# Start-up loads moved between DMA queues, decay set-up hoisted ahead of the first norm, and one weight split taken earlier in the retention loop

A Trainium2 kernel in raw Bass, reviewed for correctness before it was run.

## The reference

~~~python
import math
import jax, jax.numpy as jnp
from jax import lax
import numpy as np
D_MODEL = 1024
BATCH = 1
SEQ = 256
DEPTH = 2
DEC_BATCH = 1
DEC_SEQ = 512
PAST_LEN = 128
GRID_W = 64
N_MIXERS = 2
N_RET_LAYERS = (DEPTH + 1) // 2
N_NA_LAYERS = DEPTH // 2
RET_HEADS = 4
RET_QK_DIM = D_MODEL // RET_HEADS
RET_V_DIM = 2 * D_MODEL // RET_HEADS
RET_CHUNK = 128
ROPE_THETA = 10000.0
NA_HEADS = 16
NA_HEAD_DIM = D_MODEL // NA_HEADS
NA_MAX_ROWS = 8
NA_WIN_COLS = 16
NA_Q_COLS = 16
NA_BAND_COLS = 32
N_EXPERTS = 16
EC_CAPACITY = 2
D_FF_EXPERT = D_MODEL
PLE_DIM = 256
NORM_EPS = 1e-6
kernel_name = "hybrid_retention_natten_ec_encoder"
F32 = jnp.float32
def rms_norm(x, g):
    xf = x.astype(F32)
    y = xf * lax.rsqrt(jnp.mean(xf * xf, axis=-1, keepdims=True) + NORM_EPS)
    return (y * g.astype(F32)).astype(x.dtype)
def rope(x):
    S, d = x.shape[-2], x.shape[-1]
    inv = ROPE_THETA ** (-jnp.arange(0, d, 2, dtype=F32) / d)
    ang = jnp.arange(S, dtype=F32)[:, None] * inv[None, :]
    cos, sin = jnp.cos(ang), jnp.sin(ang)
    xf = x.astype(F32)
    x1, x2 = xf[..., : d // 2], xf[..., d // 2:]
    return jnp.concatenate([x1 * cos - x2 * sin, x1 * sin + x2 * cos], axis=-1).astype(x.dtype)
def causal_retention_chunks(q, k, v, log_g, strict):
    B, H, S, dk = q.shape
    dv = v.shape[-1]
    C = RET_CHUNK
    NC = S // C
    def chunks(t):
        return jnp.moveaxis(t.reshape(B, H, NC, C, t.shape[-1]), 2, 0)
    pos = jnp.arange(C, dtype=F32)
    diff = pos[:, None] - pos[None, :]
    mask = (diff > 0) if strict else (diff >= 0)
    decay = jnp.where(mask, jnp.exp(jnp.where(mask, diff, 0.0)[None] * log_g[:, None, None]), 0.0)
    q_decay = jnp.exp((pos + 1.0)[None, :] * log_g[:, None])[:, :, None]
    k_decay = jnp.exp((C - 1.0 - pos)[None, :] * log_g[:, None])[:, :, None]
    chunk_decay = jnp.exp(C * log_g)[:, None, None]
    def step(state, qkv):
        qc, kc, vc = qkv
        scores = jnp.einsum('bhid,bhjd->bhij', qc, kc) * decay
        inner = jnp.einsum('bhij,bhjv->bhiv', scores, vc)
        cross = jnp.einsum('bhid,bhdv->bhiv', qc * q_decay, state)
        new_state = state * chunk_decay + jnp.einsum('bhjd,bhjv->bhdv', kc * k_decay, vc)
        return new_state, inner + cross
    state0 = jnp.zeros((B, H, dk, dv), F32)
    _, out = lax.scan(step, state0, (chunks(q), chunks(k), chunks(v)))
    return jnp.moveaxis(out, 0, 2).reshape(B, H, S, dv)
def retention_mixer(h, w_in, decay_logit, gn_w, w_out):
    B, S, _ = h.shape
    proj = h @ w_in
    q, k, v, g = jnp.split(proj, [D_MODEL, 2 * D_MODEL, 4 * D_MODEL], axis=-1)
    def heads(t, d):
        return t.reshape(B, S, RET_HEADS, d).transpose(0, 2, 1, 3)
    q = rope(heads(q, RET_QK_DIM)).astype(F32)
    k = rope(heads(k, RET_QK_DIM)).astype(F32) * (RET_QK_DIM ** -0.5)
    v = heads(v, RET_V_DIM).astype(F32)
    log_g = jax.nn.log_sigmoid(decay_logit.astype(F32))
    fwd = causal_retention_chunks(q, k, v, log_g[0], False)
    def flip(t):
        return jnp.flip(t, axis=2)
    bwd = flip(causal_retention_chunks(flip(q), flip(k), flip(v), log_g[1], True))
    o = fwd + bwd
    mu = jnp.mean(o, axis=-1, keepdims=True)
    var = jnp.mean(jnp.square(o - mu), axis=-1, keepdims=True)
    o = (o - mu) * lax.rsqrt(var + NORM_EPS)
    o = o.transpose(0, 2, 1, 3).reshape(B, S, 2 * D_MODEL) * gn_w.astype(F32)
    out = (jax.nn.silu(g.astype(F32)) * o).astype(h.dtype)
    return out @ w_out
def neighbourhood_attention(h, w_in, rpb, w_out):
    B, S, _ = h.shape
    rows = S // GRID_W
    kr = min(NA_MAX_ROWS, rows)
    qkv = (h @ w_in).reshape(B, rows, GRID_W, 3, NA_HEADS, NA_HEAD_DIM).transpose(3, 0, 4, 1, 2, 5)
    q = qkv[0] * (NA_HEAD_DIM ** -0.5)
    k, v = qkv[1], qkv[2]
    n_cb = GRID_W // NA_Q_COLS
    c0 = np.arange(n_cb) * NA_Q_COLS
    band_start = np.clip(c0 - NA_WIN_COLS // 2, 0, GRID_W - NA_BAND_COLS)
    band_cols = band_start[:, None] + np.arange(NA_BAND_COLS)
    q_cols = c0[:, None] + np.arange(NA_Q_COLS)
    win_start = np.clip(q_cols - NA_WIN_COLS // 2, 0, GRID_W - NA_WIN_COLS)
    kcol = band_cols[:, None, :]
    col_valid = (kcol >= win_start[..., None]) & (kcol < win_start[..., None] + NA_WIN_COLS)
    dc_idx = np.clip(kcol - q_cols[..., None] + NA_WIN_COLS - 1, 0, 2 * NA_WIN_COLS - 2)
    mask_add = jnp.where(jnp.asarray(col_valid), 0.0, -1e30).astype(F32)[:, :, None, :]
    rpb_cols = rpb[:, :, dc_idx]
    def row_block(r):
        rs = jnp.clip(r - kr // 2, 0, rows - kr)
        k_rows = lax.dynamic_slice_in_dim(k, rs, kr, axis=2)[:, :, :, band_cols]
        v_rows = lax.dynamic_slice_in_dim(v, rs, kr, axis=2)[:, :, :, band_cols]
        q_r = lax.dynamic_index_in_dim(q, r, axis=2, keepdims=False).reshape(B, NA_HEADS, n_cb, NA_Q_COLS, NA_HEAD_DIM)
        dr_idx = rs + jnp.arange(kr) - r + NA_MAX_ROWS - 1
        bias = jnp.take(rpb_cols, dr_idx, axis=1).transpose(0, 2, 3, 1, 4).astype(F32) + mask_add
        s = jnp.einsum('bhnid,bhanjd->bhniaj', q_r, k_rows).astype(F32) + bias
        p = jax.nn.softmax(s.reshape(B, NA_HEADS, n_cb, NA_Q_COLS, kr * NA_BAND_COLS), axis=-1)
        p = p.reshape(s.shape).astype(v.dtype)
        o = jnp.einsum('bhniaj,bhanjd->bhnid', p, v_rows)
        return o.reshape(B, NA_HEADS, GRID_W, NA_HEAD_DIM)
    out = lax.map(row_block, jnp.arange(rows))
    out = out.transpose(1, 0, 3, 2, 4).reshape(B, S, D_MODEL)
    return out @ w_out
def expert_choice_moe(h, router_w, w_gate, w_up, w_down):
    B, S, D = h.shape
    n_tok = B * S
    cap = EC_CAPACITY * n_tok // N_EXPERTS
    xt = h.reshape(n_tok, D)
    aff = jax.nn.softmax((xt @ router_w).astype(F32), axis=-1)
    gates, idx = lax.top_k(aff.T, cap)
    xe = xt[idx]
    hid = jax.nn.silu(jnp.einsum('ecd,edf->ecf', xe, w_gate)) * jnp.einsum('ecd,edf->ecf', xe, w_up)
    ye = jnp.einsum('ecf,efd->ecd', hid, w_down) * gates[..., None].astype(h.dtype)
    y = jnp.zeros((n_tok, D), h.dtype).at[idx.reshape(-1)].add(ye.reshape(-1, D))
    return y.reshape(B, S, D)
def per_layer_embedding(h, p_i, norm_g, w_up, w_gate):
    gate = jax.nn.sigmoid((rms_norm(h, norm_g) @ w_gate).astype(F32))
    return ((p_i @ w_up).astype(F32) * gate).astype(h.dtype)
def trunk(x, p, ret_w_in, ret_decay_logit, ret_gn_w, ret_w_out, na_w_in, na_rpb, na_w_out,
          mix_norm, ffn_norm, ple_norm, router_w, exp_w_gate, exp_w_up, exp_w_down,
          ple_w_up, ple_w_gate, final_norm):
    h = x
    for i in range(DEPTH):
        hn = rms_norm(h, mix_norm[i])
        j = i // N_MIXERS
        if i % N_MIXERS == 0:
            h = h + retention_mixer(hn, ret_w_in[j], ret_decay_logit[j], ret_gn_w[j], ret_w_out[j])
        else:
            h = h + neighbourhood_attention(hn, na_w_in[j], na_rpb[j], na_w_out[j])
        h = h + expert_choice_moe(rms_norm(h, ffn_norm[i]), router_w[i], exp_w_gate[i], exp_w_up[i], exp_w_down[i])
        h = h + per_layer_embedding(h, p[i], ple_norm[i], ple_w_up[i], ple_w_gate[i])
    return rms_norm(h, final_norm)
def setup_inputs(seed: int = 0) -> dict:
    key = jax.random.key(seed)
    ks = jax.random.split(key, 24)
    def nrm(k, shape, scale):
        return jax.random.normal(k, shape, F32) * scale
    def gain(k, shape):
        return 1.0 + 0.05 * jax.random.normal(k, shape, F32)
    D = D_MODEL
    base_logit = jnp.asarray(np.log(2.0 ** (5 + np.arange(RET_HEADS)) - 1.0), F32)
    return {
        "x_prompt": nrm(ks[0], (BATCH, SEQ, D), 1.0),
        "x_sample": nrm(ks[1], (DEC_BATCH, DEC_SEQ, D), 1.0),
        "p_prompt": nrm(ks[2], (DEPTH, BATCH, SEQ, PLE_DIM), 1.0),
        "p_sample": nrm(ks[3], (DEPTH, DEC_BATCH, DEC_SEQ, PLE_DIM), 1.0),
        "ret_w_in": nrm(ks[4], (N_RET_LAYERS, D, 6 * D), D ** -0.5),
        "ret_decay_logit": base_logit[None, None, :] + nrm(ks[5], (N_RET_LAYERS, 2, RET_HEADS), 0.1),
        "ret_gn_w": gain(ks[6], (N_RET_LAYERS, 2 * D)),
        "ret_w_out": nrm(ks[7], (N_RET_LAYERS, 2 * D, D), (2 * D) ** -0.5),
        "na_w_in": nrm(ks[8], (N_NA_LAYERS, D, 3 * D), D ** -0.5),
        "na_rpb": nrm(ks[9], (N_NA_LAYERS, NA_HEADS, 2 * NA_MAX_ROWS - 1, 2 * NA_WIN_COLS - 1), 0.1),
        "na_w_out": nrm(ks[10], (N_NA_LAYERS, D, D), D ** -0.5),
        "mix_norm": gain(ks[11], (DEPTH, D)),
        "ffn_norm": gain(ks[12], (DEPTH, D)),
        "ple_norm": gain(ks[13], (DEPTH, D)),
        "router_w": nrm(ks[14], (DEPTH, D, N_EXPERTS), D ** -0.5),
        "exp_w_gate": nrm(ks[15], (DEPTH, N_EXPERTS, D, D_FF_EXPERT), D ** -0.5),
        "exp_w_up": nrm(ks[16], (DEPTH, N_EXPERTS, D, D_FF_EXPERT), D ** -0.5),
        "exp_w_down": nrm(ks[17], (DEPTH, N_EXPERTS, D_FF_EXPERT, D), D_FF_EXPERT ** -0.5),
        "ple_w_up": nrm(ks[18], (DEPTH, PLE_DIM, D), PLE_DIM ** -0.5),
        "ple_w_gate": nrm(ks[19], (DEPTH, D, D), D ** -0.5),
        "final_norm": gain(ks[20], (D,)),
    }
def reference(x_prompt, x_sample, p_prompt, p_sample, ret_w_in, ret_decay_logit, ret_gn_w, ret_w_out,
              na_w_in, na_rpb, na_w_out, mix_norm, ffn_norm, ple_norm, router_w, exp_w_gate, exp_w_up,
              exp_w_down, ple_w_up, ple_w_gate, final_norm):
    y_prompt = trunk(x_prompt, p_prompt, ret_w_in, ret_decay_logit, ret_gn_w, ret_w_out, na_w_in, na_rpb,
                     na_w_out, mix_norm, ffn_norm, ple_norm, router_w, exp_w_gate, exp_w_up, exp_w_down,
                     ple_w_up, ple_w_gate, final_norm)
    y_sample = trunk(x_sample, p_sample, ret_w_in, ret_decay_logit, ret_gn_w, ret_w_out, na_w_in, na_rpb,
                     na_w_out, mix_norm, ffn_norm, ple_norm, router_w, exp_w_gate, exp_w_up, exp_w_down,
                     ple_w_up, ple_w_gate, final_norm)
    return (y_prompt, y_sample)
_drawn_inputs = setup_inputs
def setup_inputs(seed=0):
    import zlib
    import numpy as np
    out = dict(_drawn_inputs(seed))
    spreads = {}
    factors = {'na_rpb': 3.38, 'ple_norm': 3.877}
    for name, (base, spread) in spreads.items():
        noise = np.random.default_rng([zlib.crc32(name.encode()), seed]).standard_normal(out[name].shape)
        drawn = base * np.exp(spread * noise) if base else spread * noise
        out[name] = __import__('jax').numpy.asarray(drawn.astype(out[name].dtype))
    for name, factor in factors.items():
        out[name] = (out[name] * factor).astype(out[name].dtype)
    return out
~~~

## The kernel before

This version passed the check below.

Parts that the change does not touch are left out, as marked.

~~~python
from contextlib import ExitStack
import numpy as np
import concourse.bass as bass
from concourse import mybir
ALU = mybir.AluOpType
ACT = mybir.ActivationFunctionType
AX_X = mybir.AxisListType.X
F32 = mybir.dt.float32
F32R = mybir.dt.float32r
BF16 = mybir.dt.bfloat16
U32 = mybir.dt.uint32
P = 128
D = 1024
DT = D // P
SEQ_P, SEQ_S = 256, 512
TOK = SEQ_P + SEQ_S
TT = TOK // P
GROUPS = [(0, SEQ_P), (SEQ_P, SEQ_S)]
HALF = 512
EPS = 1e-6
RET_HEADS, RET_DK, RET_DV = 4, 256, 512
STRIP = SEQ_S + SEQ_S - P
STRIP0 = SEQ_S - P
GRID_W = 64
NA_HEADS, NA_DH = 16, 64
QUAD = 4
QUADS = NA_HEADS // QUAD
ROWS_P, ROWS_S = SEQ_P // GRID_W, SEQ_S // GRID_W
COLS_P, COLS_S = P // ROWS_P, P // ROWS_S
NA_WIN = 16
RPB_A, RPB_B = 15, 31
RPB_PAD = 64
WIDE_S, WIDE_P = 3 * COLS_S, 3 * COLS_P
A_P = 2 * ROWS_P - 1
A0_P = RPB_A // 2 - (ROWS_P - 1)
EXPERTS = 16
CAP_P, CAP_S = 2 * SEQ_P // EXPERTS, 2 * SEQ_S // EXPERTS
CAP = CAP_P + CAP_S
PLE = 256
MASKED = -1e30
MOE_USES = ["g0", "u0", "g1", "u1", "y0", "y1"]
NA_KEYS = [(0, 2, 0), (0, 2, 256), (2, 2, 512), (2, 3, 768), (3, 3, 768), (4, 2, 1152)]
MASK_W = 1408
# ... lines 44 to 90 left out
NA_STEPS = TT * QUAD + 4
NA_DENSE = {2 * f + half: (("qk", f), (half,)) for f in range(4) for half in range(2)}
NA_DENSE.update({8: (("v", 2), (0, 1)), 9: (("v", 3), (0, 1)), 10: (("v", 4), (0,)), 11: (("v", 4), (1,)),
                 12: (("v", 5), (0,)), 13: (("v", 5), (1,))})
NA_NEXT = [("nqk", f) for f in range(4)] + [("nv", t) for t in range(2)]
NA_DENSE.update({15 + 2 * k + half: (key, (half,)) for k, key in enumerate(NA_NEXT) for half in range(2)})
NA_SPLITS = [((0, 1, 2, 3), ("s", 0)), ((4, 5, 6, 6), ("qk", 1)), ((8, 9, 10, 11), ("qk", 3)),
# ... lines 98 to 139 left out
def build(nc, x_prompt, x_sample, p_prompt, p_sample, ret_w_in, ret_decay_logit, ret_gn_w, ret_w_out,
          na_w_in, na_rpb_padded, na_w_out, mix_norm, ffn_norm, ple_norm, router_w, exp_w_gate, exp_w_up,
          exp_w_down, ple_w_up, ple_w_gate, final_norm, rope_cos, rope_sin, row_minus_col, col_mask,
          y_prompt, y_sample):
    ctx = ExitStack()
    with ctx:
        def sb(name, shape, dt=F32):
            return ctx.enter_context(nc.sbuf_tensor(name, shape, dt))
        def sem(name):
            return ctx.enter_context(nc.semaphore(name))
        rows_normed = [nc.dram_tensor(f"rows_normed{l}", [TOK, D], F32, kind="Internal").ap() for l in range(2)]
        rows_summed = [nc.dram_tensor(f"rows_summed{l}", [TOK, D], F32, kind="Internal").ap() for l in range(2)]
        bias_s = nc.dram_tensor("bias_s", [COLS_S, NA_HEADS, RPB_A, WIDE_S], F32, kind="Internal").ap()
        bias_p = nc.dram_tensor("bias_p", [COLS_P, NA_HEADS, A_P, WIDE_P], F32, kind="Internal").ap()
        KB = 1024
# ... lines 155 to 166 left out
        bias = put("bias", [P, QUAD, 8 * WIDE_S + 4 * WIDE_P], 176)
        cos_t = put("cos_t", [P, SEQ_S], 188)
        sin_t = put("sin_t", [P, SEQ_S], 190)
        gain = put("gain", [P, 2, D], 192)
        r_qk = put("r_qk", [P, 4, SEQ_S], 48)
        r_v = put("r_v", [P, 4, RET_DV], 56)
        r_s = put("r_s", [P, 4, SEQ_S], 64)
        r_ot = [put(f"r_ot{k}", [P, 4, SEQ_S], 72 + 8 * k, F32R) for k in range(2)]
        r_diff = put("r_diff", [P, STRIP], 88)
        r_strip = put("r_strip", [P, STRIP], 91.5)
        rw = put("rw", [P, 2, DT, EXPERTS], 95)
        lgt = put("lgt", [P, 8, 8], 184)
        r_tmp = put("r_tmp", [P, 4, 512], 176)
        r_og = [put(f"r_og{t}", [P, 512], kb) for t, kb in enumerate((184, 186, 192, 194))]
# ... lines 181 to 203 left out
        ident16 = sb("ident16", [P, P], BF16)
        mask = sb("mask", [P, MASK_W], BF16)
        rw_parts = [sb(f"rw_parts{k}", [P, 2, DT, EXPERTS], F32R) for k in range(2)]
        sumsq = sb("sumsq", [P, 8])
# ... lines 208 to 226 left out
        bank = [ctx.enter_context(nc.psum_tensor(f"bank{b}", [P, HALF], F32)) for b in range(8)]
# ... lines 228 to 278 left out
            if phase[0] != "n" or phase == "naout":
                goes_on.add(phase, [(c, 0) for c, (_, end) in enumerate(chunks[kind]) if end is None], passes)
        plan_chunks("ret", "ret", RET_HEADS)
        plan_chunks("ple0", "ple")
        plan_chunks("na0", "na0")
        plan_chunks("na", "na", QUADS - 1)
        plan_chunks("nal", "nal")
        plan_chunks("naout", "naout")
        plan_chunks("ple1", "ple")
        bank_full = [sem(f"bank_full{b}") for b in range(8)]
        bank_free = [sem(f"bank_free{b}") for b in range(8)]
        slot_full = [sem(f"slot_full{s}") for s in range(6)]
        raw_full = [sem(f"raw_full{b}") for b in range(2)]
        part_h, part_l = sem("part_h"), sem("part_l")
        part_used = sem("part_used")
        norm_hi = [sem(f"norm_hi{n}") for n in range(6)]
        rw_h, rw_l = sem("rw_h"), sem("rw_l")
        ret_th, ple_th, na_th = sem("ret_th"), [sem(f"ple_th{l}") for l in range(2)], sem("na_th")
        na_tl = sem("na_tl")
        dve_step, pool_step = sem("dve_step"), sem("pool_step")
        held = sem("held")
        x_in = [sem(f"x_in{g}") for g in range(2)]
        diff_in = sem("diff_in")
        const_in, bias_table, gn_in, ident_set = sem("const_in"), sem("bias_table"), sem("gn_in"), sem("ident_set")
        gain_in = [sem(f"gain_in{b}") for b in range(2)]
        norm_sq = [sem(f"norm_sq{n}") for n in range(7)]
        norm_rs = [sem(f"norm_rs{n}") for n in range(7)]
        norm_rows = [sem(f"norm_rows{n}") for n in range(7)]
        rows_out = [sem(f"rows_out{l}") for l in range(2)]
        final_out = [sem(f"final_out{b}") for b in range(2)]
        decay_abs, decay_exp = sem("decay_abs"), sem("decay_exp")
        strip_arg, strip_set = sem("strip_arg"), sem("strip_set")
        ret_rot = sem("ret_rot")
        ret_var, ret_rstd, ret_og = sem("ret_var"), sem("ret_rstd"), sem("ret_og")
        moe_exp = [sem(f"moe_exp{l}") for l in range(2)]
        moe_aff = [sem(f"moe_aff{l}") for l in range(2)]
        moe_top = [sem(f"moe_top{l}") for l in range(2)]
        moe_rows = [sem(f"moe_rows{l}") for l in range(2)]
        moe_wh = [sem(f"moe_wh{l}") for l in range(2)]
        moe_wl = [sem(f"moe_wl{l}") for l in range(2)]
        moe_wused = [sem(f"moe_wused{l}") for l in range(2)]
        moe_th = [sem(f"moe_th{l}") for l in range(2)]
        moe_added = [sem(f"moe_added{l}") for l in range(2)]
        moe_y_free = [sem(f"moe_y_free{l}") for l in range(2)]
        resid_saved = [sem(f"resid_saved{l}") for l in range(2)]
# ... lines 324 to 386 left out
        def natural_rows(src_p, src_s, tiles):
            return [(src_p.rearrange("(t p) d -> p t d", p=P), tiles[:, 0:2, :]),
                    (src_s.rearrange("(t p) d -> p t d", p=P), tiles[:, 2:TT, :])]
        def grid_rows(src_p, src_s, tiles):
            out = []
            for r in range(ROWS_P):
                out.append((src_p[r * GRID_W:(r + 1) * GRID_W, :].rearrange("(t c) d -> c t d", c=COLS_P),
                            tiles[r * COLS_P:(r + 1) * COLS_P, 0:2, :]))
            for r in range(ROWS_S):
                out.append((src_s[r * GRID_W:(r + 1) * GRID_W, :].rearrange("(t c) d -> c t d", c=COLS_S),
                            tiles[r * COLS_S:(r + 1) * COLS_S, 2:TT, :]))
            return out
        def normed(n, t):
            return xn_all[:, t, :] if n in (1, 4) else xn[:, t % 2, :]
        def row_pairs(pairs):
            n = 1 if len(pairs) == 2 else ROWS_P
            return [(int(k >= n), pair) for k, pair in enumerate(pairs)]
        def row_dmas(order):
            return ROWS_P + ROWS_S if order else 2
        block = ctx.enter_context(nc.Block())
        @block.sync
        def _(sp):
            sp.dma_start(resid[:, 0:2, :], x_prompt[0].rearrange("(t p) d -> p t d", p=P)).then_inc(x_in[0], 16)
            sp.dma_start(resid[:, 2:TT, :], x_sample[0].rearrange("(t p) d -> p t d", p=P)).then_inc(x_in[1], 16)
            def block_of(w, t0, nt, first, n):
                return w.rearrange("(t p) f -> p t f", p=P)[:, bass.ds(t0, nt), bass.ds(first, n)]
            def chunk(phase, c, *srcs):
                b = buffer_of(phase, c)
                nt, n = srcs[0].shape[1], srcs[0].shape[2]
                dst = raw[:, b, 0:nt * n * len(srcs)].rearrange("p (t f) -> p t f", t=nt)
                for k, src in enumerate(srcs):
                    sp.dma_start(dst[:, :, k * n:(k + 1) * n], src).then_inc(raw_full[b], 16)
            def ret_chunk(c, h):
                w = ret_w_in[0]
                k, half = c % 8 // 2, c % 2
                if k == 0:
                    return [block_of(w, 4 * half, 4, h * 256 + j * D, 256) for j in range(2)]
                if k < 3:
                    return [block_of(w, 4 * half, 4, h * 512 + 2 * k * D, 512)]
                return [block_of(ret_w_out[0], h * 4, 4, half * HALF, HALF)]
            for c in range(len(chunks["ret"])):
                if c >= 2:
                    raw_free(sp, "ret", c - 2, 0)
                chunk("ret", c, *ret_chunk(c, 0))
            with sp.Fori(1, RET_HEADS) as h:
                for c in range(len(chunks["ret"])):
                    raw_free(sp, "ret", (c - 2) % 16, h if c >= 2 else h - 1)
                    chunk("ret", c, *ret_chunk(c, h))
            def shifted(first, n_a, wide):
                v = na_rpb_padded[bass.ds(first, 64)]
                return bass.AP(tensor=v.tensor, offset=v.offset,
                               ap=[[RPB_A * RPB_B, NA_HEADS], [RPB_B, n_a], [1, wide]])
            with sp.Fori(0, COLS_S) as c:
                sp.dma_start(bias_s[c], shifted(RPB_PAD + NA_WIN - 1 - COLS_S - c, RPB_A, WIDE_S))\
                    .then_inc(bias_table, 16)
            with sp.Fori(0, COLS_P) as c:
                sp.dma_start(bias_p[c], shifted(RPB_PAD + A0_P * RPB_B + NA_WIN - 1 - COLS_P - c, A_P, WIDE_P))\
                    .then_inc(bias_table, 16)
            def slot_view(s):
                return wt[:, s, :].rearrange("p (t f) -> p t f", t=DT)
            def moe_loads(l, *before):
                order = [(2 * f + k, w, f) for f in range(2) for k, w in enumerate((exp_w_gate, exp_w_up))]
                order += [(4 + f, exp_w_down, f) for f in range(2)]
                matmuls_done(sp, *before)
# ... lines 451 to 494 left out
                    else:
                        raw_free(sp, phase, c - 2, i)
                    chunk(phase, c, src)
            na_chunks(0, "na", 0, lambda c: raw_free(sp, "na0", 2 + c))
            with sp.Fori(1, QUADS - 1) as q:
                na_chunks(q, "na", q, lambda c: raw_free(sp, "na", 4 + c, q - 1))
            na_chunks(QUADS - 1, "nal", 0, lambda c: raw_free(sp, "na", 4 + c, QUADS - 2))
            for c in range(4):
                if c < 2:
                    raw_free(sp, "nal", c)
                else:
                    raw_free(sp, "naout", c - 2)
                chunk("naout", c, block_of(na_w_out[0], 4 * (c % 2), 4, c // 2 * HALF, HALF))
            moe_loads(1, "naout", ("out", TT - 1, 1), 0)
            ple_loads(1, 0)
        @block.gpsimd
        def _(pool):
            chain = Chain(pool, pool_step)
            gains = [mix_norm[0], ffn_norm[0], ple_norm[0], mix_norm[1], ffn_norm[1], ple_norm[1], final_norm]
            def load_gain(n):
                pool.dma_start(gain[:, n % 2, :], gains[n].rearrange("(a d) -> a d", a=1).broadcast_to([P, D]))\
                    .then_inc(gain_in[n % 2], 16)
            load_gain(0)
            for m in (ident, ident16):
                chain.link(nc.gpsimd.memset(m[:], 0.0))
                nc.gpsimd.affine_select(out=m[:], in_=m[:], compare_op=ALU.not_equal, fill=1.0, base=0,
                                        pattern=[[-1, P]], channel_multiplier=1).then_inc(ident_set, 1)
            chain.link(nc.gpsimd.memset(minus_half[:], -0.5))
            pool.wait_ge(x_in[1], 16)
            pool.dma_start(lgt[:, 0, :], ret_decay_logit.rearrange("a b h -> a (b h)").broadcast_to([P, 8]))\
                .then_inc(diff_in, 16)
            pool.dma_start(r_diff[:, :], row_minus_col).then_inc(diff_in, 16)
            pool.dma_start(cos_t[:], rope_cos).then_inc(const_in, 16)
            pool.dma_start(sin_t[:], rope_sin).then_inc(const_in, 16)
            load_gain(1)
            pool.dma_start(mask[:], col_mask.bitcast(BF16)).then_inc(const_in, 16)
            pool.dma_start(rw[:, :, :, :].rearrange("p l t e -> p (l t) e"),
                           router_w.rearrange("l (t p) e -> p (l t) e", p=P)).then_inc(const_in, 16)
            def rsqrt(src, scale, dst, t):
                chain.link(nc.gpsimd.tensor_scalar(meansq[:, t:t + 1], src, scale, EPS, ALU.mult, ALU.add))
                return nc.gpsimd.tensor_tensor(dst, meansq[:, t:t + 1], minus_half[:, 0:1], ALU.pow)
            def norm(n, l=None, order=0):
                for t in range(TT):
                    pool.wait_ge(norm_sq[n], t + 1)
                    rsqrt(sumsq[:, t:t + 1], 1.0 / D, rstd[:, t:t + 1], t).then_inc(norm_rs[n], 1)
                if l is not None:
                    rows = grid_rows if order else natural_rows
                    for dram, src, ready, done in ((rows_summed[l], resid, norm_sq[n], resid_saved[l]),
                                                   (rows_normed[l], xn_all, norm_rows[n], rows_out[l])):
                        pool.wait_ge(ready, TT)
                        for d, tiles in rows(dram[0:SEQ_P, :], dram[SEQ_P:TOK, :], src):
                            pool.dma_start(d, tiles).then_inc(done, 16)
                if 1 <= n < 6 and l is None:
                    load_gain(n + 1)
            def mixture(l, order):
                pool.wait_ge(resid_saved[l], 16 * row_dmas(order))
                pool.wait_ge(rows_out[l], 16 * row_dmas(order))
                drained(pool, f"route{l}", "idx")
                load_gain(3 * l + 2)
                def gather(e):
                    chain.link(nc.gpsimd.tensor_copy(idx_in[:], idx_t[:, bass.ds(e, 1)]))
# ... lines 556 to 588 left out
            matmuls_done(pool, "norm0", ("t", TT - 1, 1))
            pool.dma_start(r_gn[:, :], ret_gn_w.broadcast_to([P, 2 * D])).then_inc(gn_in, 16)
            with pool.Fori(0, RET_HEADS) as h:
                chain.enter(h, TT)
# ... lines 593 to 620 left out
        def _(act):
# ... lines 622 to 625 left out
                    drained(act, "ret", ("out", 1, 3, 1), RET_HEADS - 1)
                elif n in (2, 5):
                    g = int(t >= 2)
                    act.wait_ge(resid_in[n // 3][g], 16 * ((ROWS_P, ROWS_S)[g] if n == 2 else 1))
                elif n in (3, 6):
                    act.wait_ge(ple_add[n // 3 - 1], TT + t + 1)
                else:
                    drained(act, "naout", ("out", t, 1))
            def norm(n, l=None):
                for t in range(TT + 1):
                    if t < TT:
                        resid_wait(n, t)
                        if t >= 2 and n < 6 and l is None:
                            matmuls_done(act, f"norm{n}", ("t", t - 2, 1))
                        if t >= 2 and n == 6:
                            act.wait_ge(final_out[t % 2], 16 * (t // 2))
                        nc.scalar.activation(normed(n, t), resid[:, t, :], ACT.Square,
                                             accum_out=sumsq[:, t:t + 1]).then_inc(norm_sq[n], 1)
                    for c in range(2 if t and n < 6 else 0):
                        b, _ = filled(act, f"norm{n}", ("t", t - 1, c))
                        nc.scalar.copy(xt[0][:, 4 * c:4 * c + 4, (t - 1) * P:t * P],
                                       b[:, :].rearrange("p (f n) -> p f n", f=4)).then_inc(norm_hi[n], 1)
            norm(0)
            act.wait_ge(decay_abs, 1)
            nc.scalar.activation(lgt[:, 2, :], lgt[:, 1, :], ACT.Exp, scale=-1.0).then_inc(decay_exp, 1)
            with act.Fori(0, RET_HEADS) as h:
                for g, (_, n) in enumerate(GROUPS):
                    nt = n // P
                    def split(k):
                        c = 8 * g + k
                        if c >= 2:
                            part_free(act, "ret", "ret", c - 2, h)
                        else:
                            part_free(act, "ret", "ret", c + 14, h, before=1)
                        high_of_chunk(act, "ret", c, h)
                    for k in range(5):
                        split(k)
                    if g == 0:
                        act.wait_ge(strip_arg, h + 1)
                        nc.scalar.activation(r_strip[:, :], r_strip[:, :], ACT.Exp).then_inc(strip_set, 1)
                    for t in range(nt):
                        b, done = filled(act, "ret", ("v", g, t), h)
                        nc.scalar.copy(r_v[:, t, :], b[:, :]).then_inc(done, 1)
                    split(5)
                    split(6)
                    def transposed(t):
                        b, _ = filled(act, "ret", ("tr", g, t), h)
                        nc.scalar.copy(r_ot[0][:, :, t * P:(t + 1) * P],
                                       b[:, :].rearrange("p (f n) -> p f n", f=4)).then_inc(ret_th, 1)
                    for t in range(nt):
                        b, done = filled(act, "ret", ("g", g, t), h)
                        nc.scalar.activation(r_tmp[:, t, :], b[:, :], ACT.Silu).then_inc(done, 1)
                        if t:
                            transposed(t - 1)
                    transposed(nt - 1)
                    split(7)
            act.wait_ge(const_in, 4 * 16)
            nc.scalar.copy(rw_parts[0][:], rw[:]).then_inc(rw_h, 1)
            def mixture(l):
                for k, (a, w) in enumerate(((0, 512), (512, 256))):
                    b, done = filled(act, f"route{l}", f"lt{k}")
                    nc.scalar.copy(m_lt[l][:, a:a + w], b[0:EXPERTS, 0:w]).then_inc(done, 1)
                drained(act, f"route{l}", "logit")
                nc.scalar.activation(m_lg[l][:], m_lg[l][:], ACT.Exp).then_inc(moe_exp[l], 1)
                def high(phase, key, i, dst, c):
                    b, _ = filled(act, phase, key, i)
                    nc.scalar.copy(dst[:, 4 * c:4 * c + 4, :],
                                   b[:, 0:4 * CAP].rearrange("p (f n) -> p f n", f=4)).then_inc(moe_th[l], 1)
                def split(c, n, before=None):
                    if c % 2 == 0:
                        s, first, per, _ = slot.get(f"moe{l}", c // 2, n)
                        act.wait_ge(slot_full[s], at(16 * first, 16 * per, n))
                    if before is not None:
                        parts_free(act, l, *before)
                    nc.scalar.copy(w_parts[:, c % 3, 0, :], wt[:, c // 2, c % 2 * 2048:c % 2 * 2048 + 2048])\
                        .then_inc(moe_wh[l], 1)
                def expert(phase, e, n):
                    def silu(f):
                        b, done = filled(act, phase, f"g{f}", e)
                        nc.scalar.activation(m_silu[:, f, :], b[0:CAP, :], ACT.Silu).then_inc(done, 1)
                    def splits(a, z):
                        for c in range(a, z):
                            split(c, n, (c, phase, e) if phase[0] == "m" else (c, phase, EXPERTS - 1))
                    splits(3, 4)
                    silu(0)
                    splits(4, 8)
                    silu(1)
                    splits(8, 10)
                    high(phase, "h0", e, m_hidt[0], 0)
                    if phase[0] == "m":
                        for c in range(2):
                            high(phase, f"x{c}", e, m_xt[0], c)
                    high(phase, "h1", e, m_hidt[0], 1)
                    splits(10, 12)
                    if phase[0] == "m":
                        for c in range(3):
# ... lines 722 to 820 left out
        def _(pe):
# ... lines 822 to 1011 left out
            def attention(phase, q, i):
                for u in range(NA_STEPS):
# ... lines 1014 to 1021 left out
                    if score:
# ... lines 1023 to 1025 left out
                        a = h % 2 * NA_DH
                        nc.tensor.matmul(b[:, 0:nk * P], ident16[:, :], mask[:, m0:m0 + nk * P], start=True, stop=False)
                        nc.tensor.matmul(b[:, 0:nk * P], n_qk[a:a + NA_DH, h // 2, t * P:(t + 1) * P],
                                         n_qk[a:a + NA_DH, 2 + h // 2, k0 * P:(k0 + nk) * P],
# ... lines 1030 to 1055 left out
            with pe.Fori(0, QUADS - 1) as q:
                attention("na", q, q)
            attention("nal", QUADS - 1, 0)
            for c in range(4):
                f, half = c // 2, c % 2
                parts = chunk_parts("naout", c)
                for t in range(TT):
                    if c == 0:
                        pe.wait_ge(na_tl, t + 1)
                    part_products(parts, lambda k, n, j: xt[k][:, 4 * half + j, t * P:(t + 1) * P], "naout",
                                  [("out", t, f)], 4, None, half == 0, half == 1,
                                  done=part_used if t == TT - 1 else None)
            norm(4)
            mixture(1)
            embedding_inputs(1)
            norm(5)
            embedding(1)
        @block.vector
        def _(dve):
            chain = Chain(dve, dve_step)
            v = nc.vector
            def norm(n):
                dve.wait_ge(gain_in[n % 2], 16 * (n // 2 + 1))
                for t in range(TT + 1):
                    if t < TT:
                        dve.wait_ge(norm_rs[n], t + 1)
                        v.scalar_tensor_tensor(out=normed(n, t), in0=resid[:, t, :], scalar=rstd[:, t:t + 1],
                                               in1=gain[:, n % 2, :], op0=ALU.mult, op1=ALU.mult)\
                            .then_inc(norm_rows[n], 1)
                    for c in range(2 if t and n < 6 else 0):
                        b, done = filled(dve, f"norm{n}", ("t", t - 1, c))
                        dve.wait_ge(norm_hi[n], 2 * (t - 1) + c + 1)
                        at_tile = (slice(None), slice(4 * c, 4 * c + 4), slice((t - 1) * P, t * P))
                        v.tensor_tensor(xt[1][at_tile], b[:, :].rearrange("p (f n) -> p f n", f=4),
                                        xt[0][at_tile].bitcast(F32), ALU.subtract).then_inc(done, 1)
            norm(0)
            dve.wait_ge(diff_in, 2 * 16)
            x, ax, y, s, s2, p = (lgt[:, k, :] for k in range(6))
            chain.link(v.tensor_scalar(ax, x, -1.0, None, ALU.mult))
            v.tensor_tensor(ax, ax, x, ALU.max).then_inc(decay_abs, 1)
            dve.wait_ge(decay_exp, 1)
            chain.link(v.tensor_scalar(s2, y, 2.0, None, ALU.add))
            chain.link(v.reciprocal(p, s2))
            chain.link(v.tensor_tensor(s, p, y, ALU.mult))
            chain.link(v.tensor_tensor(s2, s, s, ALU.mult))
            chain.link(v.tensor_scalar(p, s2, 1.0 / 19, None, ALU.mult))
            for k in range(17, 1, -2):
                chain.link(v.scalar_tensor_tensor(out=p, in0=p, scalar=1.0 / k, in1=s2, op0=ALU.add, op1=ALU.mult))
            chain.link(v.scalar_tensor_tensor(out=p, in0=p, scalar=1.0, in1=s, op0=ALU.add, op1=ALU.mult))
            chain.link(v.tensor_scalar(s, x, 0.0, None, ALU.min))
            chain.link(v.scalar_tensor_tensor(out=lg[:], in0=p, scalar=-2.0, in1=s, op0=ALU.mult, op1=ALU.add))
            dve.wait_ge(gn_in, 16)
            dve.wait_ge(const_in, 4 * 16)
            with dve.Fori(0, RET_HEADS) as h:
                chain.enter(h, 2 + 2 * 6 + TT)
                for g, (first, n) in enumerate(GROUPS):
                    nt = n // P
                    def splits(a, z):
                        for c in range(a, z):
                            low_of_chunk(dve, "ret", 8 * g + c, h)
                    splits(0, 4)
                    if g == 0:
                        flat = r_tmp[:, :, :].rearrange("p f n -> p (f n)")
                        a, b2 = flat[:, 0:STRIP], flat[:, STRIP:2 * STRIP]
                        chain.link(v.tensor_scalar(a, r_diff[:, :], 0.0, lg[:, bass.ds(h, 1)], ALU.max, ALU.mult))
                        chain.link(v.tensor_scalar(b2, r_diff[:, :], 0.0, lg[:, bass.ds(h + RET_HEADS, 1)],
                                                   ALU.min, ALU.mult))
                        v.tensor_tensor(r_strip[:, :], a, b2, ALU.subtract).then_inc(strip_arg, 1)
                        dve.wait_ge(strip_arg, h + 1)
                    for j in range(2):
                        t0, t1, t2, t3 = (r_tmp[:, k, 0:n] for k in range(4))
                        b, done = filled(dve, "ret", ("qk", g, 2 * j), h)
                        chain.link(v.tensor_tensor(t0, b[:, 0:n], cos_t[:, 0:n], ALU.mult))
                        v.tensor_tensor(t2, b[:, 0:n], sin_t[:, 0:n], ALU.mult).then_inc(done, 1)
                        b, done = filled(dve, "ret", ("qk", g, 2 * j + 1), h)
                        chain.link(v.tensor_tensor(t1, b[:, 0:n], sin_t[:, 0:n], ALU.mult))
                        v.tensor_tensor(t3, b[:, 0:n], cos_t[:, 0:n], ALU.mult).then_inc(done, 1)
                        chain.link(v.tensor_tensor(r_qk[:, 2 * j, 0:n], t0, t1, ALU.subtract))
                        drained(dve, "ret", ("qk", g, 2 * j + 1), h)
                        v.tensor_tensor(r_qk[:, 2 * j + 1, 0:n], t2, t3, ALU.add).then_inc(ret_rot, 1)
                        dve.wait_ge(ret_rot, at(2 * g + j + 1, 4, h))
                    splits(4, 6)
                    if g == 0:
                        dve.wait_ge(strip_set, h + 1)
# ... lines 1140 to 1144 left out
                    for t in range(nt):
# ... lines 1146 to 1154 left out
                        if t == 0:
                            splits(6, 7)
                    def transposed(t):
                        b, done = filled(dve, "ret", ("tr", g, t), h)
                        dve.wait_ge(ret_th, at(first // P + t + 1, TT, h))
                        s_t = slice(t * P, (t + 1) * P)
                        v.tensor_tensor(r_ot[1][:, :, s_t], b[:, :].rearrange("p (f n) -> p f n", f=4),
                                        r_ot[0][:, :, s_t].bitcast(F32), ALU.subtract).then_inc(done, 1)
                    for t in range(nt):
                        k = first // P + t
                        drained(dve, "ret", ("o", g, t), h)
                        drained(dve, "ret", ("g", g, t), h)
                        dve.wait_ge(ret_rstd, at(k + 1, TT, h))
                        v.scalar_tensor_tensor(out=r_og[t][:, :], in0=r_og[t][:, :], scalar=mvr[:, k:k + 1],
                                               in1=r_tmp[:, t, :], op0=ALU.mult, op1=ALU.mult).then_inc(ret_og, 1)
                        if t:
                            transposed(t - 1)
                    transposed(nt - 1)
                    splits(7, 8)
                    for f in range(2):
                        for t in range(nt):
                            b, done = filled(dve, "ret", ("out", g, t, f), h)
                            r = resid[:, first // P + t, f * HALF:(f + 1) * HALF]
                            v.tensor_tensor(r, r, b[:, :], ALU.add).then_inc(done, 1)
                chain.leave(RET_HEADS)
            dve.wait_ge(rw_h, 1)
            v.tensor_tensor(rw_parts[1][:].rearrange("p l t e -> p (l t e)"), rw[:].rearrange("p l t e -> p (l t e)"),
                            rw_parts[0][:].rearrange("p l t e -> p (l t e)").bitcast(F32), ALU.subtract).then_inc(rw_l, 1)
            def mixture(l, order):
                smax, ssum, srec = rsm[:, 0, 0:TT], rsm[:, 1, 0:TT], rsm[:, 2, 0:TT]
                def wide(x):
                    return x.rearrange("p (t a) -> p t a", a=1).broadcast_to([P, TT, EXPERTS])
                b, done = filled(dve, f"route{l}", "logit")
                logits = b[:, 0:TT * EXPERTS].rearrange("p (t e) -> p t e", t=TT)
                chain.link(v.tensor_reduce(smax, logits, AX_X, ALU.max))
                v.tensor_tensor(m_lg[l][:], logits, wide(smax), ALU.subtract).then_inc(done, 1)
                dve.wait_ge(moe_exp[l], 1)
                chain.link(v.tensor_reduce(ssum, m_lg[l][:], AX_X, ALU.add))
                chain.link(v.reciprocal(srec, ssum))
                v.tensor_tensor(m_af[l][:], m_lg[l][:], wide(srec), ALU.mult).then_inc(moe_aff[l], 1)
                for g, (first, n) in enumerate(GROUPS):
                    b, done = filled(dve, f"route{l}", f"aff{g}")
                    dst, src = m_lt[l][:, first:first + n], b[0:EXPERTS, 0:n]
                    if order:
                        rows, cols = ((ROWS_P, COLS_P), (ROWS_S, COLS_S))[g]
                        dst = dst.rearrange("e (r t c) -> e t r c", r=rows, c=cols)
                        src = src.rearrange("e (t r c) -> e t r c", r=rows, c=cols)
# ... lines 1202 to 1220 left out
                def low(phase, key, i, parts, c, count):
# ... lines 1222 to 1224 left out
                    v.tensor_tensor(parts[1][:, k, :], b[:, 0:4 * CAP].rearrange("p (f n) -> p f n", f=4),
                                    parts[0][:, k, :].bitcast(F32), ALU.subtract).then_inc(done, 1)
                def splits(a, z, n):
                    for c in range(a, z):
                        dve.wait_ge(moe_wh[l], at(c + 1, 12, n))
                        v.tensor_tensor(w_parts[:, c % 3, 1, :], wt[:, c // 2, c % 2 * 2048:c % 2 * 2048 + 2048],
                                        w_parts[:, c % 3, 0, :].bitcast(F32), ALU.subtract).then_inc(moe_wl[l], 1)
                def expert(phase, e, n):
# ... lines 1233 to 1238 left out
                    def output(f):
# ... lines 1240 to 1242 left out
                        v.tensor_scalar(m_y[:, f * HALF:(f + 1) * HALF], b[0:CAP, :], gate_t[:, bass.ds(n, 1)], None,
                                        ALU.mult).then_inc(done, 1)
                    splits(3, 6, n)
                    hidden(0)
                    splits(6, 10, n)
                    hidden(1)
                    low(phase, "h0", e, m_hidt, 0, at(3, 4, n))
# ... lines 1250 to 1252 left out
                    low(phase, "h1", e, m_hidt, 1, at(6 if more else 4, 4, n))
                    splits(10, 12, n)
                    if more:
                        splits(0, 1, n + 1)
                    output(0)
                    if more:
                        splits(1, 3, n + 1)
                    output(1)
                splits(0, 3, 0)
                for c in range(2):
                    low(f"first{l}", f"x{c}", 0, m_xt, c, c + 1)
# ... lines 1264 to 1312 left out
            def attention(phase, q, i):
                for u in range(NA_STEPS):
# ... lines 1315 to 1317 left out
                    if close and close[1] == QUAD - 1:
# ... lines 1319 to 1321 left out
                        v.tensor_tensor(n_o[:, t % 2, :].rearrange("p (h d) -> p h d", h=QUAD),
                                        b[:, 0:256].rearrange("p (h d) -> p h d", h=QUAD),
                                        rden[:].rearrange("p (h a) -> p h a", a=1).broadcast_to([P, QUAD, NA_DH]),
                                        ALU.mult).then_inc(done, 1)
                    for ph, c, k, _ in na_pieces(u - 1, phase == "na"):
# ... lines 1327 to 1376 left out
def shape_constants():
# ... lines 1378 to 1381 left out
    def window(rows, cols, tile, first, n):
        q = tile * cols + np.tile(np.arange(cols), rows)
        k = np.concatenate([(first + j) * cols + np.tile(np.arange(cols), rows) for j in range(n)])
        start = np.clip(q - NA_WIN // 2, 0, GRID_W - NA_WIN)
        ok = (k[None, :] >= start[:, None]) & (k[None, :] < start[:, None] + NA_WIN)
        return np.where(ok, 0.0, MASKED)
    mask = np.concatenate([window(ROWS_P, COLS_P, 0, 0, 2), window(ROWS_P, COLS_P, 1, 0, 2),
                           window(ROWS_S, COLS_S, 0, 0, 2), window(ROWS_S, COLS_S, 1, 0, 3),
                           window(ROWS_S, COLS_S, 3, 2, 2)], axis=1)
    assert mask.shape[1] == MASK_W and half == P
    mask_bits = (np.ascontiguousarray(mask, dtype=np.float32).view(np.uint32) >> 16).astype(np.uint16)
    return {"rope_cos": np.cos(ang).astype(np.float32), "rope_sin": np.sin(ang).astype(np.float32),
            "row_minus_col": diff.astype(np.float32), "col_mask": mask_bits}
_INS = ["x_prompt", "x_sample", "p_prompt", "p_sample", "ret_w_in", "ret_decay_logit", "ret_gn_w", "ret_w_out",
        "na_w_in", "na_rpb", "na_w_out", "mix_norm", "ffn_norm", "ple_norm", "router_w", "exp_w_gate", "exp_w_up",
        "exp_w_down", "ple_w_up", "ple_w_gate", "final_norm"]
def kernel(**inputs):
# ... lines 1399 to 1405 left out
    for name, a in given.items():
        arrays[f"in_{name}"] = a
        args.append(nc.dram_tensor(f"in_{name}", a.shape, mybir.dt.from_np(a.dtype), kind="ExternalInput").ap())
    for name, rows in (("y_prompt", SEQ_P), ("y_sample", SEQ_S)):
        args.append(nc.dram_tensor(name, (1, rows, D), F32, kind="ExternalOutput").ap())
# ... lines 1411 to 1414 left out
~~~

## The change

The change shortens the start of the kernel. The decay logits, the first norm's gain and the constant tables now go out on the sync queue, in the order in which they are needed. The log-sigmoid of the decay logits is computed on the vector and scalar engines before `norm(0)`, while the activations are still arriving. In the retention loop the vector engine takes the low part of the second group's first weight chunk between the two output halves of the first group, so that the tensor engine finds that chunk ready sooner.

~~~diff
--- before.py
+++ after.py
@@ -297,9 +297,9 @@
         na_tl = sem("na_tl")
         dve_step, pool_step = sem("dve_step"), sem("pool_step")
         held = sem("held")
         x_in = [sem(f"x_in{g}") for g in range(2)]
-        diff_in = sem("diff_in")
+        decay_in, first_gain_in = sem("decay_in"), sem("first_gain_in")
         const_in, bias_table, gn_in, ident_set = sem("const_in"), sem("bias_table"), sem("gn_in"), sem("ident_set")
         gain_in = [sem(f"gain_in{b}") for b in range(2)]
         norm_sq = [sem(f"norm_sq{n}") for n in range(7)]
         norm_rs = [sem(f"norm_rs{n}") for n in range(7)]
@@ -405,9 +405,12 @@
             return ROWS_P + ROWS_S if order else 2
         block = ctx.enter_context(nc.Block())
         @block.sync
         def _(sp):
+            sp.dma_start(lgt[:, 0, :], ret_decay_logit.rearrange("a b h -> a (b h)").broadcast_to([P, 8]))\
+                .then_inc(decay_in, 16)
             sp.dma_start(resid[:, 0:2, :], x_prompt[0].rearrange("(t p) d -> p t d", p=P)).then_inc(x_in[0], 16)
+            sp.dma_start(gain[:, 0, :], mix_norm[0:1, :].broadcast_to([P, D])).then_inc(first_gain_in, 16)
             sp.dma_start(resid[:, 2:TT, :], x_sample[0].rearrange("(t p) d -> p t d", p=P)).then_inc(x_in[1], 16)
             def block_of(w, t0, nt, first, n):
                 return w.rearrange("(t p) f -> p t f", p=P)[:, bass.ds(t0, nt), bass.ds(first, n)]
             def chunk(phase, c, *srcs):
@@ -424,8 +427,15 @@
                 if k < 3:
                     return [block_of(w, 4 * half, 4, h * 512 + 2 * k * D, 512)]
                 return [block_of(ret_w_out[0], h * 4, 4, half * HALF, HALF)]
             for c in range(len(chunks["ret"])):
+                if c == 2:
+                    sp.dma_start(r_diff[:, :], row_minus_col).then_inc(const_in, 16)
+                    sp.dma_start(cos_t[:], rope_cos).then_inc(const_in, 16)
+                    sp.dma_start(sin_t[:], rope_sin).then_inc(const_in, 16)
+                    sp.dma_start(mask[:], col_mask.bitcast(BF16)).then_inc(const_in, 16)
+                    sp.dma_start(rw[:, :, :, :].rearrange("p l t e -> p (l t) e"),
+                                 router_w.rearrange("l (t p) e -> p (l t) e", p=P)).then_inc(const_in, 16)
                 if c >= 2:
                     raw_free(sp, "ret", c - 2, 0)
                 chunk("ret", c, *ret_chunk(c, 0))
             with sp.Fori(1, RET_HEADS) as h:
@@ -513,24 +523,15 @@
             gains = [mix_norm[0], ffn_norm[0], ple_norm[0], mix_norm[1], ffn_norm[1], ple_norm[1], final_norm]
             def load_gain(n):
                 pool.dma_start(gain[:, n % 2, :], gains[n].rearrange("(a d) -> a d", a=1).broadcast_to([P, D]))\
                     .then_inc(gain_in[n % 2], 16)
-            load_gain(0)
             for m in (ident, ident16):
                 chain.link(nc.gpsimd.memset(m[:], 0.0))
                 nc.gpsimd.affine_select(out=m[:], in_=m[:], compare_op=ALU.not_equal, fill=1.0, base=0,
                                         pattern=[[-1, P]], channel_multiplier=1).then_inc(ident_set, 1)
             chain.link(nc.gpsimd.memset(minus_half[:], -0.5))
             pool.wait_ge(x_in[1], 16)
-            pool.dma_start(lgt[:, 0, :], ret_decay_logit.rearrange("a b h -> a (b h)").broadcast_to([P, 8]))\
-                .then_inc(diff_in, 16)
-            pool.dma_start(r_diff[:, :], row_minus_col).then_inc(diff_in, 16)
-            pool.dma_start(cos_t[:], rope_cos).then_inc(const_in, 16)
-            pool.dma_start(sin_t[:], rope_sin).then_inc(const_in, 16)
             load_gain(1)
-            pool.dma_start(mask[:], col_mask.bitcast(BF16)).then_inc(const_in, 16)
-            pool.dma_start(rw[:, :, :, :].rearrange("p l t e -> p (l t) e"),
-                           router_w.rearrange("l (t p) e -> p (l t) e", p=P)).then_inc(const_in, 16)
             def rsqrt(src, scale, dst, t):
                 chain.link(nc.gpsimd.tensor_scalar(meansq[:, t:t + 1], src, scale, EPS, ALU.mult, ALU.add))
                 return nc.gpsimd.tensor_tensor(dst, meansq[:, t:t + 1], minus_half[:, 0:1], ALU.pow)
             def norm(n, l=None, order=0):
@@ -644,11 +645,11 @@
                     for c in range(2 if t and n < 6 else 0):
                         b, _ = filled(act, f"norm{n}", ("t", t - 1, c))
                         nc.scalar.copy(xt[0][:, 4 * c:4 * c + 4, (t - 1) * P:t * P],
                                        b[:, :].rearrange("p (f n) -> p f n", f=4)).then_inc(norm_hi[n], 1)
-            norm(0)
             act.wait_ge(decay_abs, 1)
             nc.scalar.activation(lgt[:, 2, :], lgt[:, 1, :], ACT.Exp, scale=-1.0).then_inc(decay_exp, 1)
+            norm(0)
             with act.Fori(0, RET_HEADS) as h:
                 for g, (_, n) in enumerate(GROUPS):
                     nt = n // P
                     def split(k):
@@ -678,9 +679,9 @@
                         if t:
                             transposed(t - 1)
                     transposed(nt - 1)
                     split(7)
-            act.wait_ge(const_in, 4 * 16)
+            act.wait_ge(const_in, 5 * 16)
             nc.scalar.copy(rw_parts[0][:], rw[:]).then_inc(rw_h, 1)
             def mixture(l):
                 for k, (a, w) in enumerate(((0, 512), (512, 256))):
                     b, done = filled(act, f"route{l}", f"lt{k}")
@@ -1074,9 +1075,12 @@
         def _(dve):
             chain = Chain(dve, dve_step)
             v = nc.vector
             def norm(n):
-                dve.wait_ge(gain_in[n % 2], 16 * (n // 2 + 1))
+                if n == 0:
+                    dve.wait_ge(first_gain_in, 16)
+                else:
+                    dve.wait_ge(gain_in[n % 2], 16 * ((n + 1) // 2))
                 for t in range(TT + 1):
                     if t < TT:
                         dve.wait_ge(norm_rs[n], t + 1)
                         v.scalar_tensor_tensor(out=normed(n, t), in0=resid[:, t, :], scalar=rstd[:, t:t + 1],
@@ -1087,10 +1091,9 @@
                         dve.wait_ge(norm_hi[n], 2 * (t - 1) + c + 1)
                         at_tile = (slice(None), slice(4 * c, 4 * c + 4), slice((t - 1) * P, t * P))
                         v.tensor_tensor(xt[1][at_tile], b[:, :].rearrange("p (f n) -> p f n", f=4),
                                         xt[0][at_tile].bitcast(F32), ALU.subtract).then_inc(done, 1)
-            norm(0)
-            dve.wait_ge(diff_in, 2 * 16)
+            dve.wait_ge(decay_in, 16)
             x, ax, y, s, s2, p = (lgt[:, k, :] for k in range(6))
             chain.link(v.tensor_scalar(ax, x, -1.0, None, ALU.mult))
             v.tensor_tensor(ax, ax, x, ALU.max).then_inc(decay_abs, 1)
             dve.wait_ge(decay_exp, 1)
@@ -1103,18 +1106,19 @@
                 chain.link(v.scalar_tensor_tensor(out=p, in0=p, scalar=1.0 / k, in1=s2, op0=ALU.add, op1=ALU.mult))
             chain.link(v.scalar_tensor_tensor(out=p, in0=p, scalar=1.0, in1=s, op0=ALU.add, op1=ALU.mult))
             chain.link(v.tensor_scalar(s, x, 0.0, None, ALU.min))
             chain.link(v.scalar_tensor_tensor(out=lg[:], in0=p, scalar=-2.0, in1=s, op0=ALU.mult, op1=ALU.add))
+            norm(0)
             dve.wait_ge(gn_in, 16)
-            dve.wait_ge(const_in, 4 * 16)
+            dve.wait_ge(const_in, 5 * 16)
             with dve.Fori(0, RET_HEADS) as h:
                 chain.enter(h, 2 + 2 * 6 + TT)
                 for g, (first, n) in enumerate(GROUPS):
                     nt = n // P
                     def splits(a, z):
                         for c in range(a, z):
                             low_of_chunk(dve, "ret", 8 * g + c, h)
-                    splits(0, 4)
+                    splits(0 if g == 0 else 1, 4)
                     if g == 0:
                         flat = r_tmp[:, :, :].rearrange("p f n -> p (f n)")
                         a, b2 = flat[:, 0:STRIP], flat[:, STRIP:2 * STRIP]
                         chain.link(v.tensor_scalar(a, r_diff[:, :], 0.0, lg[:, bass.ds(h, 1)], ALU.max, ALU.mult))
@@ -1175,8 +1179,10 @@
                         for t in range(nt):
                             b, done = filled(dve, "ret", ("out", g, t, f), h)
                             r = resid[:, first // P + t, f * HALF:(f + 1) * HALF]
                             v.tensor_tensor(r, r, b[:, :], ALU.add).then_inc(done, 1)
+                        if g == f == 0:
+                            splits(8, 9)
                 chain.leave(RET_HEADS)
             dve.wait_ge(rw_h, 1)
             v.tensor_tensor(rw_parts[1][:].rearrange("p l t e -> p (l t e)"), rw[:].rearrange("p l t e -> p (l t e)"),
                             rw_parts[0][:].rearrange("p l t e -> p (l t e)").bitcast(F32), ALU.subtract).then_inc(rw_l, 1)
~~~

## The check

The check is the build for the chip, then a run in the instruction-level simulator with its race detector on. The run must end, and the outputs must be finite and agree with the reference within bounds. The ways it can end:

A. it passes
B. a data race: two accesses to the same memory (SBUF, PSUM or DRAM) that nothing orders, a PSUM bank conflict among them
C. a semaphore race: a wait that different increments can meet, or an increment or clear that is not ordered with a wait and can change what the wait sees
D. deadlock or hang: instructions wait on each other for ever, whether the build finds the cycle, the simulator stops, or the run times out
E. NaN or inf turns up in an output or on the way
F. wrong values: finite, but they differ from the reference by more than the check allows
G. a read of memory that was never written or still holds another tile's data, or an access out of bounds
H. the build refuses the kernel: no space, an operand or instruction that the hardware rules do not allow, or a check of the builder such as low-precision accumulation
I. the chip stops the program with an error

## The review, before the run

**Gain counts.** `load_gain(0)` is gone, so `gain_in[0]` now rises only for n = 2, 4, 6 and `gain_in[1]` for n = 1, 3, 5. The wait `16 * ((n + 1) // 2)` gives 16, 16, 32, 32, 48, 48 for n = 1..6, which matches. n = 0 waits on `first_gain_in`, which has one DMA. `load_gain(2)` rewrites slot 0 only in `mixture(0)`, long after the vector engine's norm 0 reads, so the two writers of that slot are ordered.

**const_in.** Five DMAs (`r_diff`, `cos_t`, `sin_t`, `mask`, `rw`) give 80. Both visible waiters ask for `5 * 16`, the full total, so a partial count cannot satisfy them. `r_diff` moved from `diff_in` to `const_in`, but its first reader is inside the vector loop, after that wait. The loads are issued at `c == 2` before `raw_free(sp, "ret", c - 2, 0)`. That matters, because the vector engine releases chunk 0 only after seeing `const_in`; the opposite order would be a cycle.

**Hoisted decay.** The vector engine waits `decay_in`, then posts `decay_abs`. The scalar engine runs Exp and posts `decay_exp`, and both engines then go on to `norm(0)`. Neither side needs anything from norm 0, so there is no cycle. `norm(0)` on the vector engine has no `chain.link`, so the `dve_step` counts before the loop are the same.

**Orderings lost by the hoist.** Formerly `decay_exp` put the vector engine behind the scalar engine's norm 0. The last `norm_hi` wait (value 12) and the last `filled` now do that, and they also cover the tensor engine's transposes.

Formerly `decay_abs` also put the scalar engine's loop behind the vector engine's norm 0. Now `split(0)` and `split(1)` may run during the final `xt[1]` subtractions. They read raw buffers and write high parts; the subtractions touch a bank and `xt`, which stays live in retention. `split(2)` needs chunk 0 released by the tensor engine, hence its low part, hence the vector engine past norm 0.

**Overlays.** `lgt` sits at 184 KB under `r_og[0]`, and gain slot 0 (192..196 KB) lies under `r_og[2]` and `r_og[3]`. Both are consumed before the vector engine reaches those writes. The moved tables were already loaded concurrently with norm 0, so their addresses are disjoint from its buffers.

**The moved split.** With g = 0, `splits(8, 9)` calls `low_of_chunk` on `8 * 0 + 8 = 8`. Group 1 then does `splits(1, 4)`, chunks 9 to 11. Each trip still takes chunks 0..15 once and in order, so cumulative `part_l` values hold.

For a deadlock: the scalar engine's high part of chunk 8 waits for chunk 6 to be released. Chunk 6 is the first column half of `ret_w_out`, used by the f = 0 outputs. The vector engine has already seen both f = 0 banks filled. Raw chunk 8 needs raw chunk 6, whose low part came from `splits(6, 7)`. The f = 1 outputs need chunk 7, split by `splits(7, 8)` earlier. Nothing waits backwards. The overwrite of chunk 6's low part is ordered through the scalar engine's `part_free` and then the chunk 8 high-part wait.

**Build rules.** None of the moved DMAs casts, since `col_mask.bitcast(BF16)` keeps two bytes. All are plain copies, which the Trainium skill's DMA page allows from the sync queue. `mix_norm[0:1, :].broadcast_to([P, D])` has the same form as the `ret_gn_w` broadcast. One semaphore more is needed.

**Numerics.** No arithmetic changes.

**Least trust.** The omitted tensor-engine lines deserve it, where an old `const_in` count or a dependence on the removed ordering could hide. The mask is used there only after routing, whose `rw_parts` already follow the 80 count.

A 0.88, B 0.04, C 0.02, D 0.03, E 0.003, F 0.01, G 0.007, H 0.009, I 0.001

Forecast: A

## The result

The version passed the check.

## Which parts matter

Each of these was run through the same check:

- the change without its part at lines 428 to 517 (from `if c >= 2:`) of the kernel before: failed with a data race ("RaceCondition: Single-core race (core 0) / WRITE(gain_61) without proper synchronization with prior op WRITE(gain_61) that updates gain_in0 to 16, but this WRITE only waited on gain_in0 >= 0. Both are SDMA packets (numbered per (queue, engine) ring, over the whole run, in the order their producers registered them): prior is packets on SWDGE queue 0 (qPoolDynamic) engines 0,1,2,3,4,5,6,7,8,9,10,11,12,13,14,15 (#0 on engine 0); current is packets on HWDGE queue of SP (qSPDynamicHW) engines 0,1,2,3,4,5,6,7,8,9,10,11,12,13,14,15 (#2 on engine 0): different D")

## Why

The version passed. One run with a part left out bears on why, and the rest is reasoned from the code.

**Gain slot 0 has one start-up writer.** The sync queue now fills it with `sp.dma_start(gain[:, 0, :], mix_norm[0:1, :]...)`, and `load_gain(0)` is gone from the gpsimd queue. The run without the part at lines 428 to 517 shows that the first does not stand without the second. That line range holds the insertion at `if c >= 2:` and, at its end, the removal of `load_gain(0)`. With `load_gain(0)` back, the detector reported `WRITE(gain_61)` on the SP queue unordered against a prior write on qPoolDynamic, which "updates gain_in0 to 16" while the later one "only waited on gain_in0 >= 0". Both DMAs carry the same row of `mix_norm`, so equal bytes did not excuse the race.

The next gain load into that slot is `load_gain(2)` in `mixture(0)`. Before it, gpsimd waits for `norm_rows[1]` to reach `TT`, through `pool.wait_ge(ready, TT)`. The vector engine posts those rows only after its `norm(0)`, which read slot 0.

**Gain counts.** Slot 0 now receives gains 2, 4, 6 on `gain_in[0]`, and slot 1 receives 1, 3, 5. `16 * ((n + 1) // 2)` asks for 16, 16, 32, 32, 48, 48. Had the old `n // 2 + 1` stayed in the `else` branch, `norm(2)` would have asked for 32 when only `load_gain(2)` had counted. The next load into that slot, `load_gain(4)`, follows gpsimd's `norm(3)`, so the kernel would hang (not run).

**Constant tables.** Five DMAs share `const_in`, and both visible waits ask for `5 * 16`. Only the full total meets them. The loads come before `raw_free(sp, "ret", c - 2, 0)`. After that line, sync would wait at `raw_free` for chunk 0, while the vector engine would stand at its `const_in` wait, ahead of `splits`. That would be a cycle if `raw_free` counts the low part, whose body is left out above (not run).

**Decay set-up.** The scalar engine meets `decay_abs` and then `norm(0)`. The vector engine posts `decay_abs`, waits `decay_exp` and then runs `norm(0)`. Both sides had to move. If only the vector side had moved, the scalar engine would be inside `norm(0)` at the first `filled`, ahead of its Exp. The vector engine would be at `decay_exp`, ahead of the rows that the transposes need. Each would wait for the other (not run).

**The moved split.** `splits(8, 9)` runs after the f = 0 outputs of group 0, and group 1 begins with `splits(1, 4)`. Chunks 0 to 15 are still taken once each and in order. Leaving `splits(0, 4)` for group 1 would have taken chunk 8 twice and, if `low_of_chunk`, whose body is left out above, counts each call, shifted every later count (not run).

**Not settled.** Only one part was left out in a run, and that run stopped at the race. In that variant the line range leaves the five tables without a loader, and `load_gain(0)` would let `norm(2)` meet its wait of 16 early; neither was reached. The tensor engine's code is mostly left out. Whether the start became faster is not shown.

## On a chip

The pass leaves real DMA timing and any gain in start-up time open; nothing shown measures either. The five loads that share `const_in` should hold on a chip, since the Trainium skill's "DMA: Bandwidth & Descriptors" page says that only the full count means all data has landed, and the printed waits ask for the whole 80.

## The review in hindsight

The forecast was right. The step that decided it was the count of who raises `gain_in` once "`load_gain(0)` is gone", together with "the two writers of that slot are ordered". The run with that part left out failed on exactly this slot.

One flaw is real: the ordering was argued as "long after the vector engine's norm 0 reads", and time orders nothing. The printed code has the actual order, `pool.wait_ge(ready, TT)` with `norm_rows[1]` ahead of `load_gain(2)`, and that line should have been quoted. The least trust went to the omitted tensor-engine lines; the only failing run shown points at the moved gain load instead.

## What to carry to other kernels

When a load moves from one DMA queue to another, check that the old issue is removed in the same change: two queues writing one buffer with no wait between them are a race even if the bytes are equal. Then recount every semaphore that the old issue used to raise, wait by wait. When several DMAs that share one semaphore are in flight together with no wait between them, wait for their full total, since an intermediate value does not say which bytes have landed.
